# Two-layer hybrid block with attention, Hyena filters, Fourier mixing and FFN

A Trainium2 kernel in Tile, and a series of changes to it. Each change is traced through the code, then its result is given.

The kernel runs two layers over a 512-row stream `X` and a 256-row context stream `Cx`, with normalisation, attention, Hyena convolution, Fourier mixing and a gated FFN. The weights that `load_w` loads and the activations they multiply are split into a rounded high part and a remainder, and `mm3` sums three matmuls per product into PSUM. `go` emits a main generator while `pump` and `step` interleave filler generators, grouped in lanes, at the yields; `need` emits a filler to its end before the code goes on. SBUF tiles rotate through tags with fixed slot counts, such as 27 for `M` and 3 for `Wr`, and PSUM has two `w` tiles and four `n` tiles. Tile generates the semaphores from the tile accesses, and `issue_after` and `behind` add ordering edges behind instructions already emitted.

## The inputs

The reference program's inputs, by name, type and shape:

~~~text
x: float32 [1, 512, 1024]
c: float32 [1, 1024]
ctx: float32 [1, 256, 1024]
c_ctx: float32 [1024]
w_mod: float32 [2, 1024, 6144]
b_mod: float32 [2, 6144]
g_pre_mix: float32 [2, 1024]
g_post_mix: float32 [2, 1024]
g_pre_ffn: float32 [2, 1024]
g_post_ffn: float32 [2, 1024]
w_in: float32 [2, 1024, 1792]
g_q: float32 [2, 64]
g_k: float32 [2, 64]
w_fourier: float32 [2, 256, 256]
w_hy_conv: float32 [2, 3, 768]
b_hy_conv: float32 [2, 768]
hy_w1: float32 [2, 33, 64]
hy_b1: float32 [2, 64]
hy_fr1: float32 [2, 64]
hy_w2: float32 [2, 64, 64]
hy_b2: float32 [2, 64]
hy_fr2: float32 [2, 64]
hy_w3: float32 [2, 64, 512]
hy_bias: float32 [2, 256]
w_out: float32 [2, 1024, 1024]
w_up: float32 [2, 1024, 5632]
w_ffn_conv: float32 [2, 3, 5632]
b_ffn_conv: float32 [2, 5632]
w_down: float32 [2, 2816, 1024]
~~~

## The kernel

This version passes the check below. Parts that the changes do not touch are left out, as marked.

~~~python
import math
from contextlib import ExitStack, contextmanager, nullcontext
import concourse.bass as bass
import concourse.tile as tile
from concourse import mybir
from concourse.masks import make_identity
F32 = mybir.dt.float32
F32R = mybir.dt.float32r
I32 = mybir.dt.int32
AF = mybir.ActivationFunctionType
ALU = mybir.AluOpType
ENG = mybir.EngineType
AX = mybir.AxisListType
PSUM = bass.MemoryType.PSUM
DRAM = bass.MemoryType.DRAM
P = 128
D = 1024
KD = 8
L = 512
C = 256
HD = 64
NH = 8
NKV = 2
DFF = 2816
MF = DFF // P
EPS = 1e-6
TWO_PI = 2.0 * math.pi
ROUND = 12582912.0
# ... lines 29 to 31 left out
PI_LO = 3.1415925
V_BMOD, V_GPM, V_GPF, V_FCW, V_FCB, V_HCW, V_HCB, V_HB = 0, 48, 56, 64, 196, 240, 258, 264
V_N = 266
class Stream:
    def __init__(self, name, T, idx):
        self.name, self.T, self.NT, self.idx = name, T, T // P, idx
def f32(ap):
    return ap.bitcast(F32)
C512, C256, CTR, CF512 = 0.216, 0.109, 0.109, 0.86
BUFS = {"M": 27, "T": 6, "L": 8, "Wr": 3, "Wh": 4, "Wl": 4, "Wm": 2}
class Net:
    def __init__(self, tc, I, out, pools):
# ... lines 44 to 50 left out
        self.Cx = Stream("c", C, 1)
    def phase(self, s, g=None):
        pass
    def add(self, name, gen, lane="mod", wait=0.0):
        self.fillers.append([gen, self.now + wait, name, lane])
    def step(self, f):
        self.phase(f[2], f[0])
        try:
            c, w = next(f[0])
        except StopIteration:
            self.fillers.remove(f)
            return
        self.now += c
        f[1] = self.now + w
    def ready(self, skip=None):
        lanes = {skip}
        for f in self.fillers:
            if f[3] not in lanes and f[1] <= self.now:
                return f
            lanes.add(f[3])
    def pump(self, g, skip=None):
        end = self.now + g
        while self.now < end:
# ... lines 74 to 84 left out
            self.step(f)
    def after(self, name, gen):
        while any(f[2] == name for f in self.fillers):
            yield 0.0, 1.0
        yield from gen
    def need(self, name):
        lane = [f[3] for f in self.fillers if f[2] == name]
        while any(f[2] == name for f in self.fillers):
            f = next(f for f in self.fillers if f[3] == lane[0])
            self.pump(f[1] - self.now, lane[0])
            self.step(f)
    def go(self, name, gen, bg=0.0):
        self.phase(name, gen)
        owed = 0.0
        for c, w in gen:
            self.now += c
            if w > 0:
                self.pump(w)
            owed += c * bg
            while owed > 0:
                f = self.ready()
                if f is None:
                    break
                t = self.now
                self.step(f)
                owed -= max(self.now - t, 0.05)
                self.now = t
            owed = min(owed, 1.0)
            self.phase(name, gen)
    def nm(self, s):
        self.n += 1
        return f"{s}{self.n}"
    def tl(self, shape, dt, tag, s=None):
        return self.sb.tile(shape, dt, tag=tag, name=self.nm(s or tag), bufs=BUFS.get(tag, 1))
    def M(self, s, dt=F32R):
        return self.tl([P, 1024], dt, "M", s)
    def T(self, cols, s="t", dt=F32, parts=P):
        return self.tl([P, 512], dt, "T", s)[:parts, :cols]
    def Ld(self, cols, s, parts=P):
        return self.tl([P, 512], F32, "L", s)[:parts, :cols]
    def small(self, s, cols, bufs=4, tag=None):
        return self.sb.tile([P, cols], F32, tag=tag or s, bufs=bufs, name=self.nm(s))
    def pw(self):
        return self.psw.tile([P, 1024], F32, tag="w", name=self.nm("pw"))
    def pn(self):
        return self.psn.tile([P, 512], F32, tag="n", name=self.nm("pn"))
    def split(self, hi, lo, src, el=None):
        nc = self.nc
        r = nc.scalar.copy(hi, src)
        (el or nc.vector).tensor_tensor(lo, src, f32(hi), op=ALU.subtract)
        return r
    def mark(self):
        last = {}
        for i in reversed(self.nc.cur_bb.bb.instructions):
            if i.engine in (ENG.Activation, ENG.DVE) and i.engine not in last:
                last[i.engine] = i
                if len(last) == 2:
                    break
        self.marks.append(last.values())
    @contextmanager
    def behind(self, n=2):
        with ExitStack() as st:
            for i in self.marks[-n] if len(self.marks) >= n else ():
                st.enter_context(self.tc.issue_after(i))
            yield
    def load_w(self, src, shape=None, el=None):
        shape = shape or [P, 1024]
        r = self.tl(shape, F32, "Wr")
        self.nc.sync.dma_start(r, src)
        h, lo = self.tl(shape, F32R, "Wh"), self.tl(shape, F32R, "Wl")
        self.split(h, lo, r, el)
        return h, lo
    def mm3(self, ps, l, r, first, last):
        nc = self.nc
        nc.tensor.matmul(ps, l[0], r[0], start=first, stop=False)
        nc.tensor.matmul(ps, l[0], r[1], start=False, stop=False)
        nc.tensor.matmul(ps, l[1], r[0], start=False, stop=last)
# ... lines 162 to 178 left out
    def sumsq_half(self, s, src, h):
        self.nc.scalar.activation(self.T(512, "junk"), src, AF.Square, accum_out=s[:, h : h + 1])
    def row_rstd(self, src):
        s = self.small("ss", 2, 6)
        for h in range(2):
            self.sumsq_half(s, src[:, h * 512 : (h + 1) * 512], h)
        return self.rsqrt(s[:, 0:1], D, s[:, 1:2])
    def const(self, n, shape):
        return self.sb.tile(shape, F32, tag=n, bufs=1, name=n)
    def conds(self):
        nc, t = self.nc, self.const
        cv = t("cv", [P, KD, 2])
        nc.sync.dma_start(cv, self.I["cvec"])
        self.cpad = t("cpad", [P, KD, 32])
        nc.vector.memset(self.cpad, 0.0)
        nc.scalar.activation(self.cpad[:, :, 0:2], cv, AF.Silu)
# ... lines 195 to 205 left out
    def more_consts(self):
        nc, I, t = self.nc, self.I, self.const
        self.sel = t("sel", [P, 2, P])
        nc.sync.dma_start(self.sel, I["sel"])
        self.bd = t("bd", [P, 2, P])
        nc.sync.dma_start(self.bd, I["bd"])
    def mod_load(self, l, b, q, tag="Wm"):
        w = self.tl([P, 4, 256], F32, tag, "wm")
        self.nc.sync.dma_start(w, self.I["w_mod"][l, b, q])
        return w
    def mod_block(self, l, b, out, ahead=None):
        nc = self.nc
        ps = self.pn()
# ... lines 219 to 229 left out
    def mod_chan(self, l, which, out, ahead=None):
        nc = self.nc
        vec = self.vec[l]
        A = self.small("modA", 16, 3).rearrange("p (k s) -> p k s", s=2)
        B = self.small("modB", 16, 3).rearrange("p (k s) -> p k s", s=2)
# ... lines 235 to 250 left out
    def mod_gate(self, l, which, streams):
        nc, I = self.nc, self.I
        G = [self.M("G", F32) for _ in streams]
# ... lines 254 to 268 left out
    def norm_pre(self, x, n):
        self.nc.scalar.activation(n, x, AF.Copy, scale=self.row_rstd(x))
        return n
    def norm_tile(self, st, t, n, AB, el=None):
        nc = self.nc
        el = el or nc.gpsimd
        A, B = AB
        kp = 1024 // st.T
        if t == 0:
            tl = [[self.M("h").rearrange("p (k t) -> p k t", k=kp) for _ in range(KD // kp)] for _ in range(2)]
            st.hh = tl
            st.h = [(tl[0][k // kp][:, k % kp, :], tl[1][k // kp][:, k % kp, :]) for k in range(KD)]
        hi, lo = st.hh
        ts = slice(t * P, (t + 1) * P)
        for b in range(2):
# ... lines 284 to 287 left out
            for k in range(4):
                c = slice(k * P, (k + 1) * P)
                a_, b_ = A[:, 4 * b + k, st.idx : st.idx + 1], B[:, 4 * b + k, st.idx : st.idx + 1]
                if k < 2 or el is nc.vector:
                    nc.vector.tensor_scalar(tf[:, c], ps[:, c], a_, b_, op0=ALU.mult, op1=ALU.add)
                else:
                    nc.scalar.activation(tf[:, c], ps[:, c], AF.Identity, scale=a_, bias=b_)
            for i in range(4 // kp):
                j = 4 * b // kp + i
                self.hi = self.split(hi[j][:, :, ts], lo[j][:, :, ts], tf[:, i * kp * P : (i + 1) * kp * P].rearrange("p (k t) -> p k t", t=P), el).ins
            yield 4 * CTR, 0.8
    def norm_all(self, st, xt, AB, pre=False):
        if not pre:
            for x in xt:
                self.norm_pre(x, x)
            yield 0.0, self.lat
        for t in range(st.NT):
            yield from self.norm_tile(st, t, xt[t], AB, self.nc.vector if pre else None)
    def proj_acc(self, st, name, l, h, tok_ap, ncol=512):
        acc = [self.pw() for _ in range((st.NT + 1) // 2)]
        for q in range(4):
            with self.behind(1) if q > 1 else nullcontext():
                hi, lo = self.load_w(self.I[name][l, h, q], [P, 2, 512])
            for t in range(st.NT):
                ps = acc[t // 2][:, (t % 2) * 512 : (t % 2) * 512 + ncol]
                for kk in range(2):
                    k = 2 * q + kk
                    lh = tuple(tok_ap(st, a, t) for a in st.h[k])
                    self.mm3(ps, lh, (hi[:, kk, :ncol], lo[:, kk, :ncol]), k == 0, k == KD - 1)
                yield 6 * ncol * C512 / 512, 0.0
        self.acc = [acc[t // 2][:, (t % 2) * 512 : (t % 2) * 512 + ncol] for t in range(st.NT)]
    def nat(self, st, a, t):
        return a[:, t * P : (t + 1) * P]
    def par(self, st, a, t):
        half = st.NT // 2
        par, i = t // half, t % half
        return a[:, i * 256 + par : i * 256 + 256 : 2]
    def load_gains(self, l):
        nc, I = self.nc, self.I
        gq = self.tl([P, 4, HD], F32, "gq")
        nc.sync.dma_start(gq, I["gqk"][l].partition_broadcast(P))
        nc.gpsimd.tensor_scalar(gq[:, 0:2], gq[:, 0:2], HD**-0.5, None, op0=ALU.mult)
        self.gq = gq
    def rope_tables(self):
        nc, I = self.nc, self.I
        self.tabs = []
        for e in range(2):
            rc = self.tl([P, 2, 4, HD], F32, "L", "rc")
            nc.gpsimd.dma_start(rc, I["rope"][e])
            tab = self.sb.tile([P, 2, 4, HD], F32, tag="rtab", bufs=2, name=self.nm("rtab"))
            for s in range(2):
                nc.gpsimd.tensor_tensor(tab[:, s], rc[:, s], self.gq[:, 2 * e + s, :].unsqueeze(1).broadcast_to([P, 4, HD]), op=ALU.mult)
            self.tabs.append(tab)
    def head_norm_rope(self, raw, nh, rstd, e, t, rope):
        nc = self.nc
        v = lambda s: self.T(nh * HD, s).rearrange("p (h d) -> p h d", d=HD)
        n = v("qn")
        nc.vector.tensor_tensor(n, raw, rstd.unsqueeze(2).broadcast_to([P, nh, HD]), op=ALU.mult)
        if not rope:
            nc.vector.tensor_tensor(n, n, self.gq[:, 2 * e, :].unsqueeze(1).broadcast_to([P, nh, HD]), op=ALU.mult)
            return n
        tab = self.tabs[e]
# ... lines 350 to 354 left out
        for b in range(2):
            nc.vector.tensor_tensor(sv[:, :, :, b, :], nv[:, :, :, 1 - b, :], gv[:, :, b, :].unsqueeze(1).broadcast_to([P, nh, 2, 16]), op=ALU.mult)
        nc.gpsimd.tensor_tensor(n, n, tab[:, 0, t, :].unsqueeze(1).broadcast_to([P, nh, HD]), op=ALU.mult)
        nc.vector.tensor_tensor(n, n, s, op=ALU.add)
        return n
    def head_sumsq(self, dst, ps, n):
        nc = self.nc
        sq = self.T(n, "sq")
        nc.scalar.activation(sq, ps, AF.Square)
        nc.vector.tensor_reduce(dst, sq.rearrange("p (h d) -> p h d", d=HD), axis=AX.X, op=ALU.add)
    def proj_q(self, l, st):
        nc = self.nc
        yield from self.proj_acc(st, "w_in_t", l, 0, self.nat)
        qraw = [self.M("qraw", F32).rearrange("p (t h d) -> p t h d", t=2, d=HD) for _ in range(st.NT // 2)]
        qss = self.small("qss", st.NT * NH, 1, tag=f"qss{st.name}")
        for t in range(st.NT):
            nc.scalar.copy(qraw[t // 2][:, t % 2], self.acc[t].rearrange("p (h d) -> p h d", d=HD))
            self.head_sumsq(qss[:, t * NH : (t + 1) * NH], self.acc[t], 512)
        self.mark()
        self.add("q" + st.name, self.post_q(st, qraw, qss), "qk")
    def post_q(self, st, qraw, qss):
        nc = self.nc
        rstd = self.rsqrt(qss, HD)
        hp = 1024 // st.T
        st.Q = [self.M("Q").rearrange("p (h t) -> p h t", t=st.T) for _ in range(NH // hp)]
        yield 0.0, 5.0 + st.NT
        pend = []
        for t in range(st.NT):
            o = self.head_norm_rope(qraw[t // 2][:, t % 2], NH, rstd[:, t * NH : (t + 1) * NH], 0, t, st is self.X)
            qs = self.M("qs").rearrange("p (h e d) -> p h e d", h=NH, e=2)
            for b in range(2):
                hs = slice(4 * b, 4 * b + 4)
                self.split(qs[:, hs, b, :], qs[:, hs, 1 - b, :], o[:, hs])
            yield 0.0, 7.0
            for b in range(2):
                ps = self.pn()
                for h in range(4):
                    nc.tensor.transpose(ps[:, h * P : (h + 1) * P], f32(qs[:, b * 4 + h].rearrange("p e d -> p (e d)")), self.ident)
                m = min(hp, 4)
                for i in range(0, 4, hp):
                    h0 = b * 4 + i
                    nc.scalar.copy(st.Q[h0 // hp][:, h0 % hp : h0 % hp + m, t * P : (t + 1) * P], ps.rearrange("p (h t) -> p h t", t=P)[:, i : i + m, :])
                yield 4 * CTR, 0.0
    def alloc_kv(self):
        self.KD_ = [self.M("KDup")[:, :768] for _ in range(NKV)]
        self.KL_ = self.M("KLo")[:, :768]
        self.V_ = [self.M("V")[:, :768].rearrange("p (t c) -> p t c", c=P) for _ in range(NKV)]
    def proj_kvf(self, l, st, full):
        nc = self.nc
        yield from self.proj_acc(st, "w_in_t", l, 1, self.par, 512 if full else 256)
        kt0 = 0 if st is self.Cx else 2
        kss = self.small("kss", st.NT * NKV, 1, tag="kss" + st.name)
        kraw = self.M("kraw", F32)[:, : st.T].rearrange("p (t h d) -> p t h d", h=NKV, d=HD)
        if full:
            st.f = [self.M("f").rearrange("p (t e d) -> p t e d", t=2, e=2) for _ in range(st.NT // 2)]
        for t in range(st.NT):
            ps = self.acc[t]
            nc.scalar.copy(kraw[:, t], ps[:, 0:P].rearrange("p (h d) -> p h d", d=HD))
            self.head_sumsq(kss[:, t * NKV : (t + 1) * NKV], ps[:, 0:P], P)
            for h in range(NKV):
                v = self.V_[h][:, kt0 + t]
                self.split(v[:, 0:HD], v[:, HD:P], ps[:, P + h * HD : P + (h + 1) * HD])
            if full:
                fv = st.f[t // 2][:, t % 2]
                self.split(fv[:, 0, :], fv[:, 1, :], ps[:, 256:512])
        self.mark()
        self.add("k" + st.name, self.post_k(st, kraw, kss, kt0), "qk")
    def post_k(self, st, kraw, kss, kt0):
        nc = self.nc
        rstd = self.rsqrt(kss, HD)
        yield 0.0, 5.0 + st.NT
        for t in range(st.NT):
            o = self.head_norm_rope(kraw[:, t], NKV, rstd[:, t * NKV : (t + 1) * NKV], 1, t, st is self.X)
            ks = self.sb.tile([P, NKV, 2, HD], F32R, tag="ks", bufs=2, name=self.nm("ks"))
            self.split(ks[:, :, 0, :], ks[:, :, 1, :], o)
            yield 0.0, 6.0
            ps = self.pn()
            for h in range(NKV):
                nc.tensor.transpose(ps[:, h * P : (h + 1) * P], f32(ks[:, h].rearrange("p e d -> p (e d)")), self.ident)
            pv = ps[:, 0:256].rearrange("p (h t) -> p h t", t=P)
            cs = slice((kt0 + t) * P, (kt0 + t + 1) * P)
            for h in range(NKV):
                nc.scalar.copy(self.KD_[h][0:64, cs], pv[0:64, h])
                nc.vector.tensor_copy(self.KD_[h][64:128, cs], pv[0:64, h])
                nc.scalar.copy(self.KL_[64 * h : 64 * h + 64, cs], pv[64:128, h])
            yield 2 * CTR, 0.0
    def conv3(self, dst, ps, w0, w1, w2, b):
        nc = self.nc
        T = dst.shape[1]
        nc.scalar.activation(dst, ps, AF.Identity, scale=w1, bias=b)
        nc.vector.scalar_tensor_tensor(dst[:, 1:T], ps[:, 0 : T - 1], w0, dst[:, 1:T], op0=ALU.mult, op1=ALU.add)
        nc.vector.scalar_tensor_tensor(dst[:, 0 : T - 1], ps[:, 1:T], w2, dst[:, 0 : T - 1], op0=ALU.mult, op1=ALU.add)
    def proj_hyena(self, l, st):
        nc = self.nc
        vec = self.vec[l]
        n = 2 if st is self.X else 4
        tl = [self.M("uc", F32).rearrange("p (m t) -> p m t", m=n) for _ in range(4 // n)]
        ap = [t[:, m, :] for t in tl for m in range(n)]
        st.x0, st.u = ap[0:2], ap[2:4]
        for i, m in enumerate((2, 4, 3, 5, 0, 1)):
            with self.tc.issue_after(self.hi if i else self.mods) if st is self.Cx else self.behind():
                w = self.load_w(self.I["w_in_c"][l, m], [P, KD, P], nc.gpsimd if st is self.Cx and i < 3 else None)
            ps = self.pw()[:, : st.T]
            for k in range(KD):
                self.mm3(ps, (w[0][:, k, :], w[1][:, k, :]), st.h[k], k == 0, k == KD - 1)
                if k % 2 and k < KD - 1:
                    yield 6 * C512 * st.T / 512, 0.0
            cw = [vec[:, V_HCW + 6 * j + m : V_HCW + 6 * j + m + 1] for j in range(3)]
            dst = self.T(st.T, "v") if m >= 4 else (st.x0 + st.u)[m]
            self.conv3(dst, ps, *cw, vec[:, V_HCB + m : V_HCB + m + 1])
            if m >= 4:
                nc.gpsimd.tensor_tensor(st.u[m - 4], st.u[m - 4], dst, op=ALU.mult)
            self.mark()
            yield 6 * C512 * st.T / 512, 0.0
    def sine(self, a, ps, b, fr):
        nc = self.nc
        T = a.shape[1]
        n = self.T(T, "sn", parts=64)
        nc.vector.tensor_scalar(a, ps, b, fr, op0=ALU.add, op1=ALU.mult)
        nc.vector.tensor_scalar(n, a, 1.0 / TWO_PI, ROUND, op0=ALU.mult, op1=ALU.add)
        nc.vector.tensor_scalar(n, n, -ROUND, None, op0=ALU.add)
        for c in (CW1, CW2, CW3):
            nc.vector.scalar_tensor_tensor(a, n, -c, a, op0=ALU.mult, op1=ALU.add)
# ... lines 478 to 480 left out
    def dft(self, key, st, ft, which):
        r = []
        for w in which:
            if key == "hdft":
                t = self.tl([P, 2, st.NT // 2, P], F32R, "L", "dft")
            else:
                t = self.tl([P, 2, st.T // 2], F32R, "L", "dft")
            self.nc.gpsimd.dma_start(t, self.I[f"{key}_{st.name}"][w, ft])
            r.append((t[:, 0], t[:, 1]))
        return r
    def half2(self, s):
        return self.T(512, s).rearrange("p (s d) -> p s d", s=2)
    def filter_taps(self, l, st, o):
        nc, I = self.nc, self.I
        half = st.NT // 2
        hw = self.sb.tile([64, 132], F32, tag="hw", bufs=2, name=self.nm("hw"))
        nc.gpsimd.dma_start(hw, I["hyw"][l])
        w3 = self.tl([64, 512], F32, "L", "hw3")
        nc.gpsimd.dma_start(w3, I["hyw3"][l])
        w1, w2 = hw[0:33, 4:68], hw[:, 68:132]
        zT = self.Ld(st.T, "zT", parts=33)
        nc.gpsimd.dma_start(zT, I["zT_" + st.name])
        src, w = zT, w1
        keep = self.M("taps", F32)
        acc = keep[:, 0:512]
        for j in range(2):
            ps = self.pn()
            nc.tensor.matmul(ps[0:64, : st.T], w, src, start=True, stop=True)
            src = self.sine(keep[0:64, 512 : 512 + st.T], ps[0:64, : st.T], hw[:, j : j + 1], hw[:, 2 + j : 3 + j])
            w = w2
            yield CF512 * st.T / 512, 9.0 * st.T / 512
        o["sd"] = sd = []
        for t in range(st.NT):
            par, i = t // half, t % half
            ps = self.pn()
            s0 = i * 256 + par
            nc.tensor.matmul(ps, src[:, s0 : s0 + 255 : 2], w3, start=True, stop=True)
            win = self.Ld(512, "win")
            nc.gpsimd.dma_start(win, I["decay_" + st.name][t])
            dec = self.T(512, "dec")
            nc.vector.tensor_tensor(dec, ps, win, op=ALU.mult)
            ab = acc if t == 0 else self.T(512, "fab")
            nc.vector.scalar_tensor_tensor(ab, dec, -1.0, dec, op0=ALU.mult, op1=ALU.max)
            if t:
                nc.gpsimd.tensor_tensor(acc, acc, ab, op=ALU.add)
            f = self.half2("fsd")
            nc.vector.tensor_tensor(f[:, 0, :], dec[:, 0:256], dec[:, 256:512], op=ALU.add)
            nc.gpsimd.tensor_tensor(f[:, 1, :], dec[:, 0:256], dec[:, 256:512], op=ALU.subtract)
            q = self.M("sd").rearrange("p (e s d) -> p e s d", e=2, s=2)
            self.split(q[:, 0], q[:, 1], f)
            sd.append(q)
            yield CF512, 1.5
        yield 0.0, 2.0
        ps = self.pn()
        for e in range(2):
            nc.tensor.matmul(ps[:, 0:256], self.ones, acc[:, e * 256 : (e + 1) * 256], start=e == 0, stop=e == 1)
        o["inv"] = inv = acc[:, 0:256]
        nc.vector.reciprocal(inv, ps[:, 0:256])
        nc.vector.tensor_scalar(inv, inv, 1.0 / st.T, None, op0=ALU.mult)
        yield CF512, 3.0
    def filter_spectrum(self, l, st, keep, o):
        nc = self.nc
        half = st.NT // 2
        sd, inv = o["sd"], o["inv"]
        for ft in range(half):
            Kt = self.M("K", F32).rearrange("p (s q d) -> p s q d", s=2, q=2)
            for s in range(2):
                mats = self.dft("hdft", st, ft, (2 * s, 2 * s + 1))
                ps = self.dft_fwd(st, mats, lambda t: (sd[t][:, 0, s, :], sd[t][:, 1, s, :]))
                eo = self.half2("keo")
                nc.vector.tensor_tensor(eo, ps.rearrange("p (e d) -> p e d", e=2), inv.unsqueeze(1).broadcast_to([P, 2, 256]), op=ALU.mult)
                nc.vector.tensor_tensor(Kt[:, s, 0, :], eo[:, 0], eo[:, 1], op=ALU.add)
                nc.gpsimd.tensor_tensor(Kt[:, s, 1, :], eo[:, s], eo[:, 1 - s], op=ALU.subtract)
                if ft == 0 and s == 1:
                    pm = self.pn()
                    for r in range(half):
                        for e in range(2):
                            nc.tensor.matmul(pm[0:32, 0:256], mats[0][0][:, r, 0:32], sd[r][:, e, 0, :], start=r == 0 and e == 0, stop=r == half - 1 and e == 1)
                    mid = self.half2("kmid")[0:1]
                    nc.vector.tensor_tensor(mid[:, 0, :], pm[0:1, 0:256], inv[0:1], op=ALU.mult)
                    nc.vector.tensor_copy(mid[:, 1, :], eo[0:1, 1, :])
                    nc.vector.tensor_scalar(Kt[0:1, 0], Kt[0:1, 0], 0.5, None, op0=ALU.mult)
                    nc.vector.tensor_scalar(Kt[0:1, 1], Kt[0:1, 1], 0.0, None, op0=ALU.mult)
                    nc.sync.dma_start(keep["mid"], mid)
                yield half * 6 * C256, 0.0
            nc.sync.dma_start(keep["K"][ft], Kt)
    def dft_fwd(self, st, mats, src):
        half = st.NT // 2
        ps = self.pn()
        for par in range(2):
            mat = mats[par]
            for r in range(half):
                self.mm3(ps[:, par * 256 : (par + 1) * 256], (mat[0][:, r, :], mat[1][:, r, :]), src(par * half + r), r == 0, r == half - 1)
        return ps
    def hyena(self, l, st, keep):
# ... lines 576 to 594 left out
        for ft in range(nf):
# ... lines 596 to 601 left out
            U = v4(self.M("U", F32))
# ... lines 603 to 624 left out
        Y = []
        for ft in range(nf):
# ... lines 627 to 632 left out
            F = U
# ... lines 634 to 713 left out
    def scores(self, st, h, t):
        nc = self.nc
        NK = 768 if st is self.X else 256
        kv = h // (NH // NKV)
        hp = 1024 // st.T
        Q = st.Q[h // hp][:, h % hp]
# ... lines 720 to 736 left out
    def attention(self, st):
        nc = self.nc
        NKT = 6 if st is self.X else 2
        T, NT = st.T, st.NT
# ... lines 741 to 743 left out
        def ahead(n):
            c = 0.0
            for _ in range(n):
                if todo:
                    c += self.scores(st, *todo.pop(0))
            return c
        yield ahead(2), 1.5
        yield ahead(lead - 2), 2.0
        LAG = 2
# ... lines 753 to 785 left out
    def attention_small(self, st):
        nc = self.nc
        T, NT = st.T, st.NT
# ... lines 789 to 791 left out
        for i in range(NH + 2):
            c = 0.0
            if i < NH:
                kv = i // g
                k64 = slice(64 * kv, 64 * kv + 64)
                Q = st.Q[i // hp][:, i % hp]
# ... lines 798 to 843 left out
    def mixf(self, st, k):
        n = 1024 // st.T
        if k // n not in st.mix:
            st.mix[k // n] = self.M("mix", F32).rearrange("p (k t) -> p k t", k=n)
        return st.mix[k // n][:, k % n, :]
    def load_r(self, src):
        x = self.M("xr", F32)
        self.nc.sync.dma_start(x, src)
        return x
    def residual(self, st, t, x, ss):
        nc = self.nc
        y = st.y[t]
        r = self.rsqrt(ss[:, 0:1], D, ss[:, 1:2])
        nc.vector.scalar_tensor_tensor(y, y, r, x, op0=ALU.mult, op1=ALU.add)
    def mix_out(self, l, st, src, dst, nxt=None):
        nc = self.nc
        T, NT = st.T, st.NT
# ... lines 861 to 871 left out
        G = st.G[0]
        def half(t, ps, h):
            hs = slice(h * 512, (h + 1) * 512)
            self.sumsq_half(ss[t], ps, h)
            nc.vector.tensor_tensor(st.y[t][:, hs], ps, G[:, hs], op=ALU.mult)
# ... lines 877 to 896 left out
    def ffn(self, l, streams):
        nc = self.nc
        vec = self.vec[l]
        G = 2
# ... lines 901 to 903 left out
        X = self.X
        g, gc = {}, {}
        def up(m):
# ... lines 907 to 928 left out
            for st in streams:
# ... lines 930 to 938 left out
                nc.scalar.activation(a, a, AF.Silu)
                nc.gpsimd.tensor_tensor(a, a, b, op=ALU.mult)
                self.split(gt[:, 0], gt[:, 1], a)
        def down(ms, first):
            end = ms[-1] == MF - 1
            ss = {(st.name, t): self.small("ss", 2, 6) for st in streams for t in range(st.NT)} if end else None
            w = {k: self.load_w(self.I["w_down"][l, k]) for k in ms}
            for st in streams[::-1]:
                gg = g if st is X else gc
                for t in range(st.NT):
                    ts = slice(t * P, (t + 1) * P)
                    if end:
                        xr = self.load_r(self.src[st.name][t])
                    for h in range(2):
                        hs = slice(h * 512, (h + 1) * 512)
                        ps = self.pn()
                        for j, k in enumerate(ms):
                            self.mm3(ps, (gg[k][:, 0, ts], gg[k][:, 1, ts]), (w[k][0][:, hs], w[k][1][:, hs]), j == 0, j == len(ms) - 1)
                        y = st.y[t][:, hs]
# ... lines 958 to 961 left out
                        if end:
                            self.sumsq_half(ss[st.name, t], y, h)
                            nc.gpsimd.tensor_tensor(y, y, st.G[1][:, hs], op=ALU.mult)
                        yield 3 * len(ms) * C512, 0.0
                    if end:
                        self.tail(st, t, xr, ss[st.name, t])
        groups = [list(range(a, a + G)) for a in range(0, MF - 4, G)] + [list(range(MF - 4, MF))]
        for i, ms in enumerate(groups):
            for j, m in enumerate(ms):
                yield from up(m)
                if i and j == 0:
                    yield from down(groups[i - 1], i == 1)
        yield 0.0, 6.0
# ... lines 975 to 977 left out
    def load_x(self, src, st):
        r = []
        for t in range(st.NT):
            x = self.M("x", F32)
            self.nc.sync.dma_start(x, src[t])
            r.append(x)
        return r
    def run(self):
        nc, I = self.nc, self.I
        X, Cx = self.X, self.Cx
        self.lat = 7.0
        self.mlat = 1.2
        self.conds()
        self.src = src = {"x": I["x"], "c": I["ctx"]}
        AB = {}
        keep = self.dr["keep"]
        X.G, Cx.G = {}, {}
        ahead = {(0, q): self.mod_load(0, 0, q, "M") for q in range(4)}
        xc = self.load_x(src["c"], Cx)
        self.consts()
        ahead.update({(b, q): self.mod_load(0, b, q, "M") for b in (1, 2, 3) for q in range(4)})
        self.more_consts()
        self.load_gains(0)
        taps = {}
        def filters(n, l, st):
            taps[n] = {}
            self.add("taps_" + n, self.filter_taps(l, st, taps[n]), "taps")
            self.add("filter_" + n, self.after("taps_" + n, self.filter_spectrum(l, st, keep[n], taps[n])), "spec")
        filters("c", 0, Cx)
        for x in xc:
            self.norm_pre(x, x)
        self.go("mod00", self.mod_chan(0, 0, AB, ahead), 1.0)
        self.mlat = 5.0
        for l in range(2):
            last = l == 1
            act = [X] if last else [X, Cx]
            if last:
                self.load_gains(l)
            self.alloc_kv()
            Cx.mix, X.mix = {}, {}
            if not last:
                xt = self.load_x(src["x"], X)
                self.go("norm_c", self.norm_all(Cx, xc, AB[0, 0], True), 0.3)
                filters("x0", 0, X)
                filters("x1", 1, X)
                self.add("norm_x", self.norm_all(X, xt, AB[l, 0]), "norm")
                self.go("hyp_c", self.proj_hyena(l, Cx), 0.5)
                self.add("hyena_c", self.after("filter_c", self.hyena(l, Cx, keep["c"])), "hyena")
                self.go("kvf_c", self.proj_kvf(l, Cx, True), 0.5)
                self.go("q_c", self.proj_q(l, Cx), 0.5)
                self.need("norm_x")
            else:
                self.need("norm_c1")
                self.go("kvf_c1", self.proj_kvf(l, Cx, False))
                self.need("norm_x1")
            self.rope_tables()
            if last:
                self.need("kc")
                self.add("gate10", self.mod_gate(1, 0, act))
                self.add("mod_f", self.mod_chan(l, 1, AB))
            self.go("hyp_x", self.proj_hyena(l, X), 0.7)
            if not last:
                self.need("kc")
                self.need("qc")
                self.add("attn_c", self.attention_small(Cx), "attn")
                self.add("four_c", self.fourier(l, Cx), "four")
                self.add("gate00", self.mod_gate(0, 0, act))
                self.add("mod_f", self.mod_chan(l, 1, AB))
            else:
                self.add("hyena_x", self.hyena(l, X, keep[f"x{l}"]), "hyena")
            self.go("q_x", self.proj_q(l, X), 0.7)
            self.go("kvf_x", self.proj_kvf(l, X, True), 0.7)
            if not last:
                self.add("hyena_x", self.after("filter_x0", self.hyena(l, X, keep[f"x{l}"])), "hyena")
                self.need("four_c")
                self.need("hyena_c")
                self.need("attn_c")
                self.need("gate00")
                self.go("out_c", self.mix_out(l, Cx, src["c"], self.dr["c"]), 1.0)
                src["c"] = self.dr["c"]
            self.go("four_x", self.fourier(l, X), 0.5)
            self.need("kx")
            self.need("qx")
            self.go("attn_x", self.attention(X), 0.5)
            self.need("hyena_x")
            self.need("mod_f")
            if last:
                self.need("gate10")
            if not last:
                xt = self.load_x(src["c"], Cx)
                self.add("norm_cf", self.norm_all(Cx, xt, AB[l, 1]), "norm")
                self.add("mod10", self.mod_chan(1, 0, AB))
            def nxt_f(t, l=l):
                n = self.norm_pre(X.y[t], self.M("xn", F32))
                self.add(f"norm_xf{t}", self.norm_tile(X, t, n, AB[l, 1]), "norm", 13.0)
            self.add("gate_f", self.mod_gate(l, 1, act))
            self.go("out_x", self.mix_out(l, X, src["x"], self.dr[f"x{l}"], nxt_f), 0.15)
            src["x"] = self.dr[f"x{l}"]
            self.need("norm_xf3")
            def tail(st, t, xr, ss):
                self.residual(st, t, xr, ss)
                if last:
                    nc.sync.dma_start(self.out[t], st.y[t])
                else:
                    if st is X:
                        nc.sync.dma_start(self.dr["x2"][t], st.y[t])
                    nm = f"norm_{st.name}1" if t == st.NT - 1 else "norm_t"
                    n = self.norm_pre(st.y[t], self.M("xn", F32))
                    self.add(nm, self.norm_tile(st, t, n, AB[1, 0]), "norm" + st.name, 13.0)
            self.tail = tail
            self.go("ffn", self.ffn(l, act), 0.1)
            if not last:
                src["x"] = self.dr["x2"]
def hybrid(tc, I, out):
    with (
        tc.tile_pool(name="sb", bufs=1) as sb,
        tc.tile_pool(name="psw", bufs=2, space=PSUM) as psw,
        tc.tile_pool(name="psn", bufs=4, space=PSUM) as psn,
        tc.tile_pool(name="dr", bufs=1, space=DRAM) as drp,
    ):
        d = lambda n, shape: drp.tile(shape, F32, name=n)
        dr = {n: d("spill_" + n, [T // P, P, D]) for n, T in (("c", C), ("x0", L), ("x1", L), ("x2", L))}
        dr["keep"] = {n: {"K": d("k_" + n, [T // 256, P, 2, 2, 256]), "mid": d("m_" + n, [1, 2, 256])} for n, T in (("c", C), ("x0", L), ("x1", L))}
        Net(tc, I, out, (sb, psw, psn, dr)).run()
def _hilo(a):
    import numpy as np
    a = np.asarray(a, np.float64)
    f = a.astype(np.float32)
    hi = ((f.view(np.uint32) + np.uint32(0x800)) & np.uint32(0xFFFFF000)).view(np.float32)
    lo = (a - hi.astype(np.float64)).astype(np.float32)
    lo = ((lo.view(np.uint32) + np.uint32(0x800)) & np.uint32(0xFFFFF000)).view(np.float32)
    return hi, lo
def _shape_constants():
    import numpy as np
    c = {}
    for name, T in (("x", L), ("c", C)):
        H = T // 2
        R = H // P
        ev, od, k = 2 * np.arange(H), 2 * np.arange(H) + 1, np.arange(H)
        fwd = []
        for fn in (np.cos, np.sin):
            for n in (ev, od):
                fwd.append(fn(2 * np.pi * ((n[:, None] * k[None, :]) % (2 * T)) / (2 * T)))
        alt = np.where(np.arange(H) % 2 == 0, 1.0, -1.0)
        fwd[2][:, 0] = alt
        fwd[3][:, 0] = alt
        def tiles(m):
            h, l = _hilo(m)
            return np.stack([a.reshape(R, P, -1).transpose(1, 0, 2) for a in (h, l)], 1)
        c[f"hdft_{name}"] = np.stack([tiles(m).reshape(P, 2, R, R, P).transpose(3, 0, 1, 2, 4) for m in fwd])
        c[f"hinv_{name}"] = np.stack([tiles(fwd[j].T).transpose(2, 0, 1, 3) for j in (0, 2, 1, 3)])
        sc = 1.0 / math.sqrt(T * 64)
        fd = []
        for n in (ev, od):
            ang = 2 * np.pi * ((n[:, None] * k[None, :]) % T) / T
            m = np.concatenate([np.cos(ang), np.sin(ang)], 1) * sc
            fd.append(np.stack([a.reshape(R, P, T) for a in _hilo(m)]))
        c[f"fdft_{name}"] = np.stack(fd)
        f = np.float32
        t = np.linspace(0.0, 1.0, T, dtype=f)[:, None]
        bands = np.linspace(1e-4, 15, 16, dtype=f)
        ang = f(2.0 * math.pi) * np.arange(T, dtype=f)[:, None] / f(T) * bands[None, :]
        z = np.concatenate([t, np.cos(ang), -np.sin(ang)], -1).astype(f)
        c[f"z_{name}"] = z
        deltas = np.abs(np.linspace(math.log(1e-2) / 1.5, math.log(1e-2) / 0.3, 256, dtype=f))
        dec = np.exp(-t * deltas[None, :]).astype(f)
        two = np.concatenate([dec, dec], 1)
        two[0, 256:] = 0.0
        perm = np.concatenate([ev, od])
        c[f"decay_{name}"] = two[perm].reshape(T // P, P, 512)
    for name in "xc":
        c["zT_" + name] = c.pop("z_" + name).T.copy()
    f = np.float32
    row = np.repeat(np.arange(L // 64, dtype=f), 64)
    col = np.tile(np.arange(64, dtype=f), L // 64)
    inv = f(10000.0) ** (-np.arange(0, 32, 2, dtype=f) / f(32))
    ar, ac = row[:, None] * inv[None, :], col[:, None] * inv[None, :]
    cos = np.concatenate([np.cos(ar), np.cos(ar), np.cos(ac), np.cos(ac)], 1)
    sin = np.concatenate([-np.sin(ar), np.sin(ar), -np.sin(ac), np.sin(ac)], 1)
    perm = np.concatenate([np.arange(0, L, 2), np.arange(1, L, 2)])
    tabs = []
    for order in (np.arange(L), perm):
        tabs.append(np.stack([a[order].reshape(4, P, 64).transpose(1, 0, 2) for a in (cos, sin)], 1))
    c["rope"] = np.stack(tabs).astype(f)
    sel = np.zeros((P, 2, P), f)
# ... lines 1163 to 1166 left out
    j = np.arange(64)
    a64 = 2 * np.pi * ((j[:, None] * j[None, :]) % 64) / 64
    bd = np.zeros((P, 2, P))
    for g in range(2):
        s = slice(64 * g, 64 * g + 64)
        bd[s, 0, s] = np.cos(a64)
        bd[s, 1, s] = -np.sin(a64)
    c["bd"] = bd.astype(f)
    return {k: np.ascontiguousarray(v, dtype=f) for k, v in c.items()}
def _layout(i):
    import numpy as np
    i = {k: np.asarray(v) for k, v in i.items()}
    a = {}
    a["x"] = i["x"].reshape(L // P, P, D)
    a["ctx"] = i["ctx"].reshape(C // P, P, D)
    a["cvec"] = np.stack([i["c"].reshape(KD, P).T, i["c_ctx"].reshape(KD, P).T], 2)
    a["w_mod"] = i["w_mod"].reshape(2, 2, 4, P, 12, 2, 256).transpose(0, 4, 5, 1, 3, 2, 6).reshape(2, 12, 4, P, 4, 256)
    cols = lambda v, n: v.reshape(2, n, P).transpose(0, 2, 1)
    a["vec"] = np.concatenate(
        [cols(i["b_mod"], 48), cols(i["g_pre_mix"], 8), cols(i["g_pre_ffn"], 8), cols(i["w_ffn_conv"], 132), cols(i["b_ffn_conv"], 44),
         cols(i["w_hy_conv"], 18), cols(i["b_hy_conv"], 6), cols(i["hy_bias"], 2)], 2)
    b = i["b_mod"].reshape(2, 6, D)
    a["rows"] = np.stack([b[:, 2], i["g_post_mix"], b[:, 5], i["g_post_ffn"]], 1).reshape(2, 4, 2, 1, 512)
    sw = np.concatenate([np.arange(16, 32), np.arange(0, 16), np.arange(48, 64), np.arange(32, 48)])
    a["gqk"] = np.stack([i["g_q"], i["g_q"][:, sw], i["g_k"], i["g_k"][:, sw]], 1).reshape(2, 1, 4, HD)
    half = lambda w: w.reshape(2, 4, 2, P, 2, 512).transpose(0, 4, 1, 3, 2, 5)
    a["w_in_t"] = half(i["w_in"][:, :, :1024])
    a["w_in_c"] = i["w_in"][:, :, 1024:].reshape(2, KD, P, 6, P).transpose(0, 3, 2, 1, 4)
    a["w_out"] = half(i["w_out"])
    a["w_up"] = i["w_up"].reshape(2, KD, P, 2, MF, P).transpose(0, 4, 3, 2, 1, 5)
    a["w_down"] = i["w_down"].reshape(2, MF, P, D)
    a["w_fourier"] = i["w_fourier"].reshape(2, 2, P, 256).transpose(0, 2, 1, 3)
    hyw = np.zeros((2, 64, 132), np.float32)
    hyw[:, :, 0], hyw[:, :, 1], hyw[:, :, 2], hyw[:, :, 3] = i["hy_b1"], i["hy_b2"], i["hy_fr1"], i["hy_fr2"]
    hyw[:, :33, 4:68] = i["hy_w1"]
    hyw[:, :, 68:132] = i["hy_w2"]
    a["hyw3"] = i["hy_w3"]
    a["hyw"] = hyw
    return {k: np.ascontiguousarray(v) for k, v in a.items()}
def kernel(**inputs):
    import concourse.bacc as _bacc
    from concourse.bass_utils import run_bass_kernel_spmd as _run
    nc = _bacc.Bacc("TRN2", target_bir_lowering=False, num_devices=1)
    arrays = {**_layout(inputs), **_shape_constants()}
    I = {n: nc.dram_tensor(n, v.shape, mybir.dt.from_np(v.dtype), kind="ExternalInput").ap() for n, v in arrays.items()}
    out = nc.dram_tensor("out_0", (L // P, P, D), F32, kind="ExternalOutput").ap()
    with tile.TileContext(nc, schedule_with_timeline_sim=True) as tc:
        hybrid(tc, I, out)
    r = _run(nc, [arrays], core_ids=[0])
    return r.results[0]["out_0"].reshape(1, L, D)
~~~

## The check

Each version is built for the chip and then run in the instruction-level simulator with its race detector on. The run must end, and the outputs must be finite and agree with the reference within bounds. A version can fail by a data race (a PSUM bank conflict among them), a semaphore race, a deadlock, NaN or inf, wrong values, a read of memory that it has not written, or a refusal by the build. The simulator fills memory that was never written with NaN and refuses most reads of bytes that still belong to an earlier tile. Tile gives a tile its slot at its first write; tiles of one tag take their slots in the order in which the code first writes them, while other ready work may be reordered; a deadlock over slots is found when the kernel is built.

## Change 1, to the kernel above

This one passes the check and is taken as given; some later changes start from it.

~~~diff
--- before.py
+++ after.py
@@ -999,9 +999,9 @@
         self.more_consts()
         self.load_gains(0)
         taps = {}
-        def filters(n, l, st):
+        def filters(n, l, st, after=""):
             taps[n] = {}
-            self.add("taps_" + n, self.filter_taps(l, st, taps[n]), "taps")
+            self.add("taps_" + n, self.after(after, self.filter_taps(l, st, taps[n])), "taps")
             self.add("filter_" + n, self.after("taps_" + n, self.filter_spectrum(l, st, keep[n], taps[n])), "spec")
         filters("c", 0, Cx)
         for x in xc:
@@ -1020,8 +1020,8 @@
                 self.go("norm_c", self.norm_all(Cx, xc, AB[0, 0], True), 0.3)
                 filters("x0", 0, X)
                 filters("x1", 1, X)
+                self.go("hyp_c", self.proj_hyena(l, Cx), 0.5)
                 self.add("norm_x", self.norm_all(X, xt, AB[l, 0]), "norm")
-                self.go("hyp_c", self.proj_hyena(l, Cx), 0.5)
                 self.add("hyena_c", self.after("filter_c", self.hyena(l, Cx, keep["c"])), "hyena")
                 self.go("kvf_c", self.proj_kvf(l, Cx, True), 0.5)
                 self.go("q_c", self.proj_q(l, Cx), 0.5)
~~~

## Change 2, to the kernel above

~~~diff
--- before.py
+++ after.py
@@ -370,7 +370,6 @@
         for t in range(st.NT):
             nc.scalar.copy(qraw[t // 2][:, t % 2], self.acc[t].rearrange("p (h d) -> p h d", d=HD))
             self.head_sumsq(qss[:, t * NH : (t + 1) * NH], self.acc[t], 512)
-        self.mark()
         self.add("q" + st.name, self.post_q(st, qraw, qss), "qk")
     def post_q(self, st, qraw, qss):
         nc = self.nc
@@ -417,7 +416,6 @@
             if full:
                 fv = st.f[t // 2][:, t % 2]
                 self.split(fv[:, 0, :], fv[:, 1, :], ps[:, 256:512])
-        self.mark()
         self.add("k" + st.name, self.post_k(st, kraw, kss, kt0), "qk")
     def post_k(self, st, kraw, kss, kt0):
         nc = self.nc
@@ -451,9 +449,8 @@
         tl = [self.M("uc", F32).rearrange("p (m t) -> p m t", m=n) for _ in range(4 // n)]
         ap = [t[:, m, :] for t in tl for m in range(n)]
         st.x0, st.u = ap[0:2], ap[2:4]
-        for i, m in enumerate((2, 4, 3, 5, 0, 1)):
-            with self.tc.issue_after(self.hi if i else self.mods) if st is self.Cx else self.behind():
-                w = self.load_w(self.I["w_in_c"][l, m], [P, KD, P], nc.gpsimd if st is self.Cx and i < 3 else None)
+        for m in (2, 4, 3, 5, 0, 1):
+            w = self.load_w(self.I["w_in_c"][l, m], [P, KD, P])
             ps = self.pw()[:, : st.T]
             for k in range(KD):
                 self.mm3(ps, (w[0][:, k, :], w[1][:, k, :]), st.h[k], k == 0, k == KD - 1)
~~~

The change removes the `mark` calls from `proj_q` and `proj_kvf`, and the `issue_after` and `behind` edges and the `nc.gpsimd` choice from `load_w` in `proj_hyena`. Two things are to be checked: whether the `Wr`, `Wh` and `Wl` slots and the `pw` tiles can always be released without those edges, and whether the marks that `behind(1)` in `proj_acc` now finds precede the work they order.

Each trip of `for m in (2, 4, 3, 5, 0, 1):` first writes one `Wr`, one `Wh`, one `Wl` and one `pw` tile, against 3, 4, 4 and 2 slots. `Wr` is read only by the two instructions of `split`, the hi and lo tiles by the subtraction in `split` and 24 matmuls, and `ps` by the three instructions of `conv3`. All of them stand in the same trip, and none reads a later trip's tile. The diff touches no `yield` and no tile call, and a mark never moves `self.now`, so fillers enter at the same points and every tag keeps its order of first writes. The lost edges were extra ordering only, and slots return without them. The subtraction on `nc.vector` reads two SBUF tiles that both start at partition 0.

`mark` walks `reversed(self.nc.cur_bb.bb.instructions)`, so it finds only instructions already emitted. A mark from the last trip of `proj_hyena` holds `conv3`'s activation and its second `scalar_tensor_tensor`, which use nothing that a following `proj_acc` loads. `behind(1)` therefore points backwards and closes no cycle.

Verdict: it passes the check.

Result: the version passed the check.

## Change 3, on top of change 1

~~~diff
--- before.py
+++ after.py
@@ -1089,6 +1089,7 @@
             if not last:
                 src["x"] = self.dr["x2"]
 def hybrid(tc, I, out):
+    eng = mybir.EngineType
     with (
         tc.tile_pool(name="sb", bufs=1) as sb,
         tc.tile_pool(name="psw", bufs=2, space=PSUM) as psw,
@@ -1098,7 +1099,8 @@
         d = lambda n, shape: drp.tile(shape, F32, name=n)
         dr = {n: d("spill_" + n, [T // P, P, D]) for n, T in (("c", C), ("x0", L), ("x1", L), ("x2", L))}
         dr["keep"] = {n: {"K": d("k_" + n, [T // 256, P, 2, 2, 256]), "mid": d("m_" + n, [1, 2, 256])} for n, T in (("c", C), ("x0", L), ("x1", L))}
-        Net(tc, I, out, (sb, psw, psn, dr)).run()
+        with tc.manual_schedule(engines={eng.PE}):
+            Net(tc, I, out, (sb, psw, psn, dr)).run()
 def _hilo(a):
     import numpy as np
     a = np.asarray(a, np.float64)
@@ -1180,7 +1182,7 @@
     a["x"] = i["x"].reshape(L // P, P, D)
     a["ctx"] = i["ctx"].reshape(C // P, P, D)
     a["cvec"] = np.stack([i["c"].reshape(KD, P).T, i["c_ctx"].reshape(KD, P).T], 2)
-    a["w_mod"] = i["w_mod"].reshape(2, 2, 4, P, 12, 2, 256).transpose(0, 4, 5, 1, 3, 2, 6).reshape(2, 12, 4, P, 4, 256)
+    a["w_mod"] = i["w_mod"].reshape(2, 4, 2, P, 12, 512).transpose(0, 4, 1, 3, 2, 5)
     cols = lambda v, n: v.reshape(2, n, P).transpose(0, 2, 1)
     a["vec"] = np.concatenate(
         [cols(i["b_mod"], 48), cols(i["g_pre_mix"], 8), cols(i["g_pre_ffn"], 8), cols(i["w_ffn_conv"], 132), cols(i["b_ffn_conv"], 44),
@@ -1210,7 +1212,7 @@
     arrays = {**_layout(inputs), **_shape_constants()}
     I = {n: nc.dram_tensor(n, v.shape, mybir.dt.from_np(v.dtype), kind="ExternalInput").ap() for n, v in arrays.items()}
     out = nc.dram_tensor("out_0", (L // P, P, D), F32, kind="ExternalOutput").ap()
-    with tile.TileContext(nc, schedule_with_timeline_sim=True) as tc:
+    with tile.TileContext(nc) as tc:
         hybrid(tc, I, out)
     r = _run(nc, [arrays], core_ids=[0])
     return r.results[0]["out_0"].reshape(1, L, D)
~~~

The change wraps `run` in `tc.manual_schedule` for PE, drops `schedule_with_timeline_sim=True`, and lays out `w_mod` as two row blocks of 512 columns per quarter. Two things are to be checked: whether PE's written order can proceed with the slots that the `sb`, `psw` and `psn` tiles are given, and whether `w_mod` has the shape and element order that `mod_load` and `mod_block` read.

`proj_acc` takes two `pw` tiles when `st.NT` is 4, which equals `bufs=2`, and `proj_q` drains them after the last quarter; the pools keep their slot counts. A fixed order on PE decides when a product is computed, while its operands stay the same and Tile still generates the semaphores. Such an order can stop the build, but it cannot alter a number. By its name, the dropped timeline option likewise bears on scheduling.

`mod_load` copies `I["w_mod"][l, b, q]` into a `[P, 4, 256]` tile. In the version it starts from, piece j of quarter q holds row block 4·(q%2)+j and column half q//2. The new slice is `[P, 2, 512]`, also 1024 floats per partition, so the copy fills the tile in that order: piece j now holds row block 2q+j//2 and column half j%2.

For q=0, j=1 the tile should hold block 1, columns 0–255, and receives block 0, columns 256–511. Only q=0, j=0 and q=3, j=3 agree, so 14 of 16 pieces are misplaced. `mod_load` and `mod_block` are unchanged, so the modulation `norm_tile` applies is wrong, and the output with it.

Verdict: it gives wrong values.

Result: the version gave wrong values.

~~~text
output 0 (1, 512, 1024): relative error 1.208e+00 (under 2e-2 is asked for); farthest at (0, 217, 424): 7.385463714599609 for -10.472475051879883
~~~

## Change 4, on top of change 1

~~~diff
--- before.py
+++ after.py
@@ -326,7 +326,7 @@
         nc, I = self.nc, self.I
         gq = self.tl([P, 4, HD], F32, "gq")
         nc.sync.dma_start(gq, I["gqk"][l].partition_broadcast(P))
-        nc.gpsimd.tensor_scalar(gq[:, 0:2], gq[:, 0:2], HD**-0.5, None, op0=ALU.mult)
+        nc.vector.tensor_scalar(gq[:, 0:2], gq[:, 0:2], HD**-0.5, None, op0=ALU.mult)
         self.gq = gq
     def rope_tables(self):
         nc, I = self.nc, self.I
@@ -370,7 +370,6 @@
         for t in range(st.NT):
             nc.scalar.copy(qraw[t // 2][:, t % 2], self.acc[t].rearrange("p (h d) -> p h d", d=HD))
             self.head_sumsq(qss[:, t * NH : (t + 1) * NH], self.acc[t], 512)
-        self.mark()
         self.add("q" + st.name, self.post_q(st, qraw, qss), "qk")
     def post_q(self, st, qraw, qss):
         nc = self.nc
@@ -417,7 +416,6 @@
             if full:
                 fv = st.f[t // 2][:, t % 2]
                 self.split(fv[:, 0, :], fv[:, 1, :], ps[:, 256:512])
-        self.mark()
         self.add("k" + st.name, self.post_k(st, kraw, kss, kt0), "qk")
     def post_k(self, st, kraw, kss, kt0):
         nc = self.nc
~~~

The change moves the scaling of `gq` in `load_gains` from `nc.gpsimd` to `nc.vector` and removes the `mark` calls from `proj_q` and `proj_kvf`. Two things are to be checked: whether the scaled `gq` is ordered after its DMA and before its readers in both layers, and whether the older marks that `behind` now picks still let the `Wr`, `Wh` and `Wl` slots rotate without a cycle.

`gq` has one slot, since `BUFS` does not name its tag. The DMA on `nc.sync` writes the tile, `tensor_scalar` reads and writes the same `gq[:, 0:2]`, and `rope_tables` and `head_norm_rope` read it. Tile tracks these accesses, so the scaling waits for the DMA and the readers of `gq[:, 0:2]` wait for the scaling, with either engine. Source and destination coincide exactly, so the Vector engine's two ports never overwrite unread elements. Layer 0 emits `rope_tables` and finishes `kc`, `qc`, `kx` and `qx` through `need` before `load_gains(l)` of layer 1, so the slot's readers precede the second DMA. Both layers read scaled gains.

`mark` stores instructions already in `cur_bb`, so `marks[-1]` and `marks[-2]` always lie earlier in the code. A mark of `proj_hyena` is `conv3` work, which needs that trip's `Wr`, `Wh`, `Wl` and `pw`. Tags are first written in code order, so those tiles have their slots ahead of any `load_w` ordered behind the mark. No `yield` or tile call changes, so each tag's sequence stands, and the older edges close no cycle.

Verdict: it passes the check.

Result: the version passed the check.
